# A change to a kernel

A Trainium2 kernel in raw Bass. Each change is traced through the code before it is run; then its result is given, and at the end why.

## The inputs

From the reference program:

~~~python
D_MODEL = 1024
BATCH = 1
SEQ = 256
DEPTH = 1
CHUNK = 64
PLE_DIM = 256
EPS = 1e-6
D_SGU = 1024
SGU_BLOCK = 128
SGU_HEADS = 8
SGU_HEAD_DIM = D_SGU // SGU_HEADS
D_CONV = 1024
CONV_WIDTH = 31
D_POOL = 1024
POOL_WINDOWS = (2, 4, 8, 16)
POOL_GROUPS = len(POOL_WINDOWS)
POOL_GROUP_DIM = D_POOL // POOL_GROUPS
N_BRANCH = 3
D_IN = 2 * D_SGU + 2 * D_CONV + D_POOL + N_BRANCH * D_MODEL
SPLITS = (2 * D_SGU, 2 * D_SGU + 2 * D_CONV, 2 * D_SGU + 2 * D_CONV + D_POOL)
D_FF = -(-8 * D_MODEL // (3 * 256)) * 256
DEPTH_2 = 2
N_MIXERS = 2
N_RET_LAYERS = (DEPTH_2 + 1) // 2
N_MLA_LAYERS = DEPTH_2 // 2
DN_ALPHA = (2.0 * DEPTH_2) ** 0.25
DN_BETA = (8.0 * DEPTH_2) ** -0.25
LN_EPS = 1e-5
ROPE_BASE = 10000.0
RET_HEADS = 4
RET_DK = D_MODEL // RET_HEADS
RET_DV = 2 * RET_DK
RET_HK = RET_HEADS * RET_DK
RET_HV = RET_HEADS * RET_DV
RET_IN = 2 * RET_HK + 2 * RET_HV
RET_CHUNK = 128
MLA_HEADS = 8
MLA_NOPE = 128
MLA_ROPE = 64
MLA_VDIM = 128
MLA_Q_RANK = 384
def setup_inputs(seed=0):
    out = dict(first_inputs(seed))
    for name, value in second_inputs(seed + 1).items():
        if name != "x":
            out[name + "_2"] = value
    return out
def setup_inputs(seed=0):
    import zlib
    import numpy as np
    out = dict(_drawn_inputs(seed))
    spreads = {}
    factors = {'g_sgu_v': 3.093,
     'b_sgu_v': 7.964,
     'b_dw': 3.241,
     'b_conv_ln': 7.104,
     'ret_gn_g_2': 8.0,
     'ret_gn_b_2': 8.0,
     'mla_q_norm_2': 8.0,
     'mla_kv_norm_2': 8.0,
     'peer_u_2': 2.939}
    for name, (base, spread) in spreads.items():
        noise = np.random.default_rng([zlib.crc32(name.encode()), seed]).standard_normal(out[name].shape)
        drawn = base * np.exp(spread * noise) if base else spread * noise
        out[name] = __import__('jax').numpy.asarray(drawn.astype(out[name].dtype))
    for name, factor in factors.items():
        out[name] = (out[name] * factor).astype(out[name].dtype)
    return out
~~~

## The kernel

This version passes the check below. Parts that the changes do not touch are left out, as marked.

~~~python
import math
from contextlib import ExitStack, contextmanager
import concourse.bass as bass
from concourse import mybir
FP32 = mybir.dt.float32
I32 = mybir.dt.int32
U32 = mybir.dt.uint32
ALU = mybir.AluOpType
ACT = mybir.ActivationFunctionType
AX = mybir.AxisListType
P = 128
D = 1024
S = 256
KT = D // P
# ... lines 15 to 17 left out
CONV = 31
PAD = CONV - 1
# ... lines 20 to 46 left out
BANKS = 4
# ... lines 48 to 70 left out
_COLS = [("g_mix_pre", 8), ("w_dw", 8 * CONV), ("b_dw", 8), ("g_conv_ln", 8), ("b_conv_ln", 8), ("s_pool", 8),
# ... lines 72 to 78 left out
NCOL = _n
class Chain:
    def __init__(self, eng, sem, plain=None):
        self.eng, self.sem, self.n, self.i, self.per, self.plain = eng, sem, 0, None, 0, plain
# ... lines 83 to 87 left out
    def link(self, ins):
        self.n += 1
        ins.then_inc(self.sem, 1)
        self.eng.wait_ge(self.sem, self.n if self.i is None else self.n + self.i * self.per)
    def step(self, ins):
        self.n += 1
        ins.then_inc(self.sem, 1)
# ... lines 95 to 97 left out
    def link_alone(self, ins):
        self.link(ins)
        if self.i is not None:
            self.eng.sem_inc(self.plain, 1)
class Turns:
# ... lines 103 to 107 left out
    def leave(self, times):
        assert self.n - self.at == self.per == BANKS
        self.n, self.i = self.at + BANKS * times, None
# ... lines 111 to 116 left out
    def bank(self):
        return self.banks[self.n % BANKS]
    def wait_full(self):
        self.wait(self.full[self.n % BANKS], self.n // BANKS + 1)
# ... lines 121 to 124 left out
    def wait_free(self):
        self.wait(self.free[self.n % BANKS], self.n // BANKS)
    def wait_stored(self, use):
        self.wait(self.free[use % BANKS], use // BANKS + 1)
    def release(self, ins):
        ins.then_inc(self.free[self.n % BANKS], 1)
        self.n += 1
    def filled(self, ins):
        ins.then_inc(self.full[self.n % BANKS], 1)
        self.n += 1
@contextmanager
def repeat(eng, times, *counters):
    with eng.Fori(0, times) as i:
        for c, per in counters:
            c.enter(i, per)
        yield i
    for c, _ in counters:
        c.leave(times)
def build(nc, stream, first_heads, ret_out_held, keys, cols, rows, x_cm, p_cm, sgu_wt, rcnt_in, positions, decay, uv0, uv1, out):
    ctx = ExitStack()
    with ctx:
        def sb(name, shape, dt=FP32):
            return ctx.enter_context(nc.sbuf_tensor(name, shape, dt))
        def sem(name):
            return ctx.enter_context(nc.semaphore(name))
        WR = sb("w_ring", [P, SLOTS, TILES, P])
        CO = sb("channel_vectors", [P, NCOL])
        RO = sb("row_vectors", [P, 2, D])
        IDENT = sb("ident", [P, P])
        ALPHA_I = sb("alpha_ident", [P, P])
        ONES = sb("ones", [P, P])
        X0 = sb("x0", [P, KT, S])
        X1 = sb("x1", [P, KT, S])
        SC = sb("scratch", [P, KT, S])
        QW = sb("first_query_weights", [P, 2, TILES, P])
        AR = sb("arena", [P, 120 * S])
        def region(tile, n, t=S, dt=None):
            a = AR[:, int(tile * S):int(tile * S) + n * t].rearrange("p (k t) -> p k t", t=t)
            return a if dt is None else a.bitcast(dt)
# ... lines 164 to 169 stand in the diff
        PB = region(28.5, 2, ZPAD + S)
        POOLED = region(31, KT)
        POOLMIX = region(39, KT)
        U = region(47, KT)
        VT = region(55, TT, D)
        AIN = region(63, KT)
        GATES = [region(71 + KT * u, 2 * TT, 2 * S) for u in range(3)]
        SPLIT_X, SPLIT_C, SPLIT_P = (region(at, 4 * STEPS, P) for at in (63, 17, 95))
        BRANCHES = [region(at, 2 * TT, 2 * S) for at in (103, 39, 55)]
        MERGED = region(9, KT)
        RC = region(103, 4)
        SG = region(107, 4)
        WS = AR[:, 111 * S:115 * S].rearrange("p (h i) -> p h i", i=P)
        PT = region(115, 2)
        F = region(0, FT)
        MO = region(31, KT)
        PL = region(39, KT)
        SPLIT = region(47, 4 * STEPS, P)
        GA, GB, UA, UB = (AR[:, (63 + 2 * j) * S:(65 + 2 * j) * S] for j in range(4))
        FTM = region(71, TT, 2 * S)
        SPLIT_F = region(75, 2 * FT, P)
        FO = region(97, 2 * TT, 2 * S)
        QK = region(0, 16)
        V = region(16, TT, 2048)
        GTM = region(32, TT, 2048)
        SPLIT_R = region(48, 4 * STEPS, P)
        NORM_G = X0[:, :, :].rearrange("p k t -> p (k t)").rearrange("p (a d) -> p a d", d=D)
        NORM_B = RO
# ... lines 198 to 235 left out
        X1W = X1[:, :, :].rearrange("p k t -> p (k t)").rearrange("p (a b) -> p a b", b=P)
# ... lines 237 to 263 left out
        ACC = [psum(f"acc{i}") for i in range(BANKS)]
        AUX = [psum(f"aux{i}") for i in range(4)]
# ... lines 266 to 270 left out
        def seven_sums(unit, j):
            w = SEVEN_UNITS[unit][2]
            t = QW[:, (SEVEN_STEP0[unit] + j) % 2, :, :].rearrange("p a b -> p (a b)")
            return t[:, 0:2 * w], t[:, 0:w], t[:, w:2 * w], t[:, 1024:1024 + w], t[:, 1536:1536 + w]
        def row(layer, s):
            return s if layer else (2, 3, 4, 5, 7, 0, 1, 6)[s]
        def halves(bank):
            return bank[:, :].rearrange("p (a t) -> p a t", a=2)
        def col(name, k=0, n=1):
            return CO[:, COL[name] + k:COL[name] + k + n]
        w_full = [sem(f"w_full{i}") for i in range(SLOTS)]
        w_free = [sem(f"w_free{i}") for i in range(SLOTS)]
        acc_full = [sem(f"acc_full{i}") for i in range(BANKS)]
        acc_free = [sem(f"acc_free{i}") for i in range(BANKS)]
        act_chain, dve_chain, pool_chain = sem("act_chain"), sem("dve_chain"), sem("pool_chain")
        x_loaded = [sem(f"x_loaded{i}") for i in range(4)]
        cols_loaded, rows_loaded = sem("cols_loaded"), sem("rows_loaded")
        small_loaded, sgu_w_loaded, pos_loaded = sem("small_loaded"), sem("sgu_w_loaded"), sem("pos_loaded")
        decay_loaded = sem("decay_loaded")
        p_loaded = sem("p_loaded")
        ones_ready, ident_ready, pads_ready = sem("ones_ready"), sem("ident_ready"), sem("pads_ready")
        squares_ready = sem("squares_ready")
        folded = sem("folded")
        sums_ready = sem("sums_ready")
        var_ready = sem("var_ready")
        root_ready = sem("root_ready")
# ... lines 297 to 302 stand in the diff
        steps_done, product_ended, banks_read = sem("steps_done"), sem("product_ended"), sem("banks_read")
        silu_done, f_ready, f_turned, f_stored = sem("silu_done"), sem("f_ready"), sem("f_turned"), sem("f_stored")
        f_squared, f_scaled, f_back = sem("f_squared"), sem("f_scaled"), sem("f_back")
        f_added = sem("f_added")
        mix_squared, mix_scaled, mix_back, mix_added = sem("mix_squared"), sem("mix_scaled"), sem("mix_back"), sem("mix_added")
        input_ready = sem("input_ready")
        input_ready_act = sem("input_ready_act")
        spatial_loaded = sem("spatial_loaded")
        heads_gated = sem("heads_gated")
        norm_loaded, g_active, norm_used = sem("norm_loaded"), sem("g_active"), sem("norm_used")
        projected = sem("projected")
        tokens_ready, tokens_gained = sem("tokens_ready"), sem("tokens_gained")
        turned_act, turned_dve = sem("turned_act"), sem("turned_dve")
        held_loaded = sem("held_loaded")
        early_loaded, third_loaded = sem("early_loaded"), sem("third_loaded")
        residual_added = sem("residual_added")
        h_ready_act, h_ready_dve = sem("h_ready_act"), sem("h_ready_dve")
        scaled = sem("scaled")
        gate_half = sem("gate_half")
        pooled_ready = sem("pooled_ready")
        sgu_w_ready = sem("sgu_w_ready")
        mix_ready = sem("mix_ready")
        ple_gated = sem("ple_gated")
        freq_act, freq_dve = sem("freq_act"), sem("freq_dve")
        angles_ready, sines_ready = sem("angles_ready"), sem("sines_ready")
        iota_ready = sem("iota_ready")
# ... lines 329 to 350 left out
        def _(sp):
            for j in (0, 2):
                sp.dma_start(X0[:, 2 * j:2 * j + 2, :], x_cm[:, 2 * j:2 * j + 2, :]).then_inc(x_loaded[j], 16)
# ... lines 354 to 380 left out
        def _(pe):
# ... lines 382 to 395 left out
            def entered(ins, slot):
                if slot is not None:
                    ins.then_inc(w_free[slot], 1)
# ... lines 399 to 463 left out
            def pairs(x, kt, tiles, halves_ready=None, i=None):
                for o in range(tiles):
                    if o % 2 == 0:
                        ring.wait_free()
                    last = output_tile(x, kt, o % 2, i, halves_ready if o == 0 else None)
                    if o % 2 or o == tiles - 1:
                        ring.filled(last)
# ... lines 471 to 489 left out
            def loop(fn, times, *args):
                t0 = t[0]
                with repeat(pe, times, (ring, BANKS)) as i:
# ... lines 493 to 495 left out
            def need_input():
                n["inp"] += 1
                pe.wait_ge(input_ready, n["inp"])
            def need_half(k):
# ... lines 500 to 502 left out
                n["inp_act"] += 1
                pe.wait_ge(input_ready_act, n["inp_act"])
            def need_half_act(k):
                if k % (KT // 2) == 0:
                    need_input_act()
            def stored_by_evacuation(uses=BANKS):
                for u in range(ring.n - uses, ring.n):
                    ring.wait_stored(u)
            def channel_sums(x, kt, half=0, per=None):
                for k in range(kt):
                    if per and k % per == 0:
                        n["squares"] += 1
                        pe.wait_ge(squares_ready, n["squares"])
                    last = nc.tensor.matmul(AUX[3 - half][:, 0:S], ONES[:, :], x[:, k, :],
                                            start=(k == 0), stop=(k == kt - 1))
                last.then_inc(sums_ready, 1)
            def square_sums(x=SC, kt=KT, half=0, per=None):
                channel_sums(x, kt, half, per or kt)
            def folded_sums(half=0):
                n["folded"] += 1
                pe.wait_ge(folded, n["folded"])
                nc.tensor.matmul(AUX[3 - half][:, 0:S], ONES[:, :], SC[:, 0, :], start=True, stop=True)\
                  .then_inc(sums_ready, 1)
            def idle_products(count, bank=AUX[0]):
                for _ in range(count):
                    nc.tensor.matmul(bank[:, 0:P], ONES[:, :], ONES[:, :], start=True, stop=True)
# ... lines 529 to 536 stand in the diff
            token_major(X1, KT, 2)
            pe.wait_ge(pooled_ready, 1)
            for g in range(4):
                pairs(POOLED[:, 2 * g:2 * g + 2, :], 2, 2)
            mixed_uses = ring.n
            def pool_stored(bank):
                ring.wait_stored(mixed_uses - BANKS + (bank - mixed_uses) % BANKS)
            def sums_from(base):
                return lambda j: pe.wait_ge(split_pool, base + j + 1)
            for u in range(3):
                for j in range(STEPS):
                    seven_step(u, j, X1, SPLIT_X, sums_from(0) if u == 0 else None, None,
                               pool_stored if u == 0 and j == 0 else None)
                if u == 1:
                    n["squares"] += 2
                if u < 2:
                    folded_sums()
            for j in range(STEPS):
                seven_step(BRANCH, j, POOLMIX, SPLIT_P, sums_from(STEPS))
            need_input()
            pe.wait_ge(sgu_w_ready, 1)
            for h in range(8):
                if h in (2, 4, 6):
                    pe.wait_ge(banks_read, 7 * BRANCH + 4 + h // 2)
                for b in range(TT):
                    c = (h % 2) * S + b * P
                    last = nc.tensor.matmul(AUX[(h // 2 + 3) % 4][:, c:c + P], VT[:, b, h * P:(h + 1) * P], WS[:, h, :],
# ... lines 564 to 581 left out
            idle_products(10, AUX[3])
# ... lines 583 to 604 left out
            idle_products(24, AUX[3])
# ... lines 606 to 611 left out
            for unit in range(FFN_UNITS):
                for j in range(STEPS):
                    seven_step(FFN_IN + unit, j, X1, SPLIT, (lambda j: pe.wait_ge(x_scaled, j + 1)) if unit == 0 else None,
# ... lines 615 to 623 left out
            pe.wait_ge(p_loaded, 16)
            pe.wait_ge(first_copied, FFN_OUT + 1)
            pe.wait_ge(banks_read, 7 * FFN_OUT + 3)
            pairs(PT, 2, 8)
# ... lines 628 to 633 left out
            pairs(X0, KT, 8, need_x)
# ... lines 635 to 638 left out
            loop(pairs, 2, X1, KT, 8, need_gated)
            qk_uses = ring.n
            def rotated_out(bank):
                ring.wait_stored(qk_uses - BANKS + (bank - qk_uses) % BANKS)
            for u in range(2):
                for j in range(STEPS):
                    seven_step(RET_G + u, j, X1, SPLIT_R, None, 2 * STEPS + FT // 2 if u == 0 else None,
# ... lines 646 to 656 left out
            for u in range(2):
                for j in range(STEPS):
                    seven_step(VALUES + u, j, X1, SPLIT_R, None, None, None,
# ... lines 660 to 695 left out
            def add_residual(c, tt, stop):
                for j in range(4):
                    last = nc.tensor.matmul(AUX[2 * tt + c][:, j * P:(j + 1) * P],
                                            X1[:, 4 * c + j, tt * P:(tt + 1) * P], ALPHA_I[:, :], start=False, stop=stop and j == 3)
# ... lines 700 to 750 left out
            def first_queries(ready):
                ring.wait_free()
                for c in range(2):
                    for k in range(KT):
                        if c == 0:
                            ready(k)
                        last = nc.tensor.matmul(ring.bank()[:, c * P:(c + 1) * P], early_weights(0)[:, 2 * k + c, :],
                                                X0[:, k, 0:P], start=(k == 0), stop=(k == KT - 1))
                ring.filled(last)
            def early_step(head, tt, k):
                if k == 0:
                    ring.wait_free()
                last = nc.tensor.matmul(ring.bank()[:, 0:2 * P], X0[:, k, tt * P:(tt + 1) * P],
# ... lines 764 to 843 left out
            def query_step(layer, u, s):
# ... lines 845 to 853 left out
                last = nc.tensor.matmul(ring.bank()[:, half * S:(half + 1) * S], w[:, 0, :], X0[:, k, :],
# ... lines 855 to 913 left out
            pairs(X1, KT, 6, need_h)
            square_sums(kt=3)
            pairs(X1, KT, 1)
            square_sums(SC[:, 3:5, :], kt=2, half=1)
            need_input()
            pairs(CN, 3, 12)
            t[0] += 4
            need_input()
            pairs(CN[:, 3:5, :], 2, 8)
# ... lines 923 to 981 left out
        def _(pool):
            chain = Chain(pool, pool_chain)
            link = chain.link
            nc.gpsimd.memset(ONES[:, :], 1.0).then_inc(ones_ready, 1)
            nc.gpsimd.memset(PADH[:, :, 0:PAD], 0.0)
# ... lines 987 to 1005 left out
            pool.wait_ge(input_ready, 2)
            for j in range(STEPS):
                split(X1, SPLIT_X, j)
            pool.wait_ge(split_pool, STEPS)
            pool.wait_ge(sgu_w_loaded, 16)
            link(nc.gpsimd.memset(WS[P // 2:P, :, 0:P // 2], 0.0))
            pool.sem_inc(sgu_w_ready, 1)
            pool.wait_ge(small_loaded, 16)
            for u in range(8, 12):
                pool.wait_ge(acc_free[u % BANKS], u // BANKS + 1)
            for g in range(len(WINDOWS)):
# ... lines 1017 to 1023 left out
                link(nc.gpsimd.tensor_tensor(POOLED[:, 2 * g:2 * g + 2, :], src[:, :, ZPAD:ZPAD + S],
                                             RC[:, g:g + 1, :].broadcast_to([P, 2, S]), ALU.mult))
# ... lines 1026 to 1029 left out
            for u in range(20, 24):
                pool.wait_ge(acc_free[u % BANKS], u // BANKS + 1)
# ... lines 1032 to 1054 left out
            pool.wait_ge(input_ready, 4)
# ... lines 1056 to 1074 left out
                        for s in range(TOPK):
                            n = par * TOPK + s
                            pool.wait_ge(slot_free, free0 + n + 1 + i * 2 * TOPK)
                            if par == 0 and layer == 0 and s in (4, 5):
                                pool.wait_ge(rows_left, s - 3)
                            if par == 0 and s == RING - 2:
                                pool.wait_ge(projected, TT * (layer + 1))
                            if par == 0 and layer and s == RING - 1:
                                pool.wait_ge(tokens_ready, 8)
                            if s % 8 == 0:
                                pool.wait_ge(idx_ready, 2 * (layer * UNITS + par) + s // 8 + 1 + i * 4)
                            if not isinstance(i, int):
                                pool.sem_inc(waits_passed, 1)
                            if isinstance(i, int) and n == 2 * TOPK - 1:
                                pool.wait_ge(last_index, layer + 1)
                                halves_of = uv.rearrange("e (h d) -> (e h) d", h=2)
                                gather(s, slice(0, D), halves_of, LAST_I[:, 0:1], gathered[s % RING])
                                gather(s, slice(D, 2 * D), halves_of, LAST_I[:, 1:2], last_half)
                            else:
                                gather(s, slice(0, 2 * D), uv, EIDX[:, par, s:s + 1], gathered[s % RING])
                with pool.Fori(0, UNITS // 2 - 1) as i:
                    gathers(i)
                gathers(UNITS // 2 - 1)
        @block.scalar
        def _(act):
            chain = Chain(act, act_chain)
# ... lines 1101 to 1113 stand in the diff
            def evacuate_tm(func, dst):
                ring.wait_full_alone()
                ring.release(nc.scalar.activation(dst, ring.bank()[:, :], func))
            def root(x, times=1):
                for _ in range(times):
                    n["roots"] += 1
                    act.wait_ge(var_ready, n["roots"])
                    nc.scalar.activation(x[:, :], x[:, :], ACT.Sqrt).then_inc(root_ready, 1)
            def square(dst, src):
                n["centred"] += 1
                act.wait_ge(centred, n["centred"])
                nc.scalar.activation(dst, src, ACT.Square).then_inc(squares_ready, 1)
            def square_halves(src):
                for k in (0, KT // 2):
                    square(SC[:, k:k + KT // 2, :], src[:, k:k + KT // 2, :])
            def gain_bias(dst, src, g, b, func=ACT.Identity):
                for half in range(2):
                    n["scaled"] += 1
                    act.wait_ge(scaled, n["scaled"])
                    for k in range(half * KT // 2, (half + 1) * KT // 2):
                        last = nc.scalar.activation(dst[:, k, :], src[:, k, :], func, bias=col(b, k), scale=col(g, k))
                    last.then_inc(input_ready_act, 1)
            for j in range(4):
                act.wait_ge(x_loaded[j], 16)
# ... lines 1138 to 1148 stand in the diff
            for s in range(4):
                evacuate(ACT.Gelu_apprx_tanh, U[:, 2 * s:2 * s + 2, :])
            for c in range(2):
                for tt in range(TT):
                    evacuate_tm(ACT.Gelu_apprx_tanh, VT[:, tt, c * 512:(c + 1) * 512])
            for s in range(4):
                ring.wait_full()
                act.wait_ge(cols_loaded, 16)
                nc.scalar.activation(POOLMIX[:, 2 * s, :], ring.bank()[:, 0:S], ACT.Copy, scale=col("s_pool", 2 * s))
                ring.release(nc.scalar.activation(POOLMIX[:, 2 * s + 1, :], ring.bank()[:, S:2 * S], ACT.Copy,
                                                  scale=col("s_pool", 2 * s + 1)))
            def copy_first(unit):
                u1 = seven_results(unit)[0]
                act.wait_ge(product_ended, 5 * unit + 1)
                nc.scalar.activation(u1, SEVEN[1][:, 0:SEVEN_UNITS[unit][2]], ACT.Copy).then_inc(first_copied, 1)
            def gates(u):
                copy_first(u)
                for tt, c, read in PARTS:
                    act.wait_ge(banks_read, 7 * u + read)
                    x = GATES[u][:, 2 * tt + c, :]
                    nc.scalar.activation(x, x, ACT.Sigmoid).then_inc(gated, 1)
            gates(0)
            square_halves(CV)
            act.dma_start(SPATIAL, rows[2].partition_broadcast(P)).then_inc(spatial_loaded, 16)
            root(RT)
            gates(1)
            root(RS)
# ... lines 1176 to 1192 left out
            for s in range(4):
                act.wait_ge(mix_added, s + 1)
                nc.scalar.activation(X1[:, 2 * s, :], X0[:, 2 * s, :], ACT.Copy, scale=col("g_ffn_pre", 2 * s))
                nc.scalar.activation(X1[:, 2 * s + 1, :], X0[:, 2 * s + 1, :], ACT.Copy,
                                     scale=col("g_ffn_pre", 2 * s + 1)).then_inc(x_scaled, 1)
                nc.scalar.activation(SC[:, 2 * s:2 * s + 2, :], X0[:, 2 * s:2 * s + 2, :], ACT.Square)\
# ... lines 1199 to 1216 left out
            act.dma_start(POSI[:, 0, :], positions.partition_broadcast(P)).then_inc(pos_loaded, 16)
            act.dma_start(DC[:, 0, :], decay.partition_broadcast(P)).then_inc(decay_loaded, 16)
            for s in range(4):
                evacuate(ACT.Copy, PL[:, 2 * s:2 * s + 2, :])
            for s in range(4):
# ... lines 1222 to 1224 left out
                ring.release(nc.scalar.activation(SG[:, 2 * (s % 2):2 * (s % 2) + 2, :], halves(ring.bank()), ACT.Sigmoid))
# ... lines 1226 to 1230 left out
            act.dma_start(NORM_B[:, :, :], rows[11:13].partition_broadcast(P)).then_inc(norm_loaded, 16)
            act.dma_start(NORM_G, rows[9:11].partition_broadcast(P)).then_inc(norm_loaded, 16)
# ... lines 1233 to 1253 left out
            act.dma_start(RO[:, :, :], rows[3:5].partition_broadcast(P)).then_inc(rows_loaded, 16)
# ... lines 1255 to 1275 left out
            def peer(layer):
                def store_queries(head):
                    evacuate(ACT.Copy, QT[:, :, :])
                def store_early(head, tt):
                    ring.wait_full_alone()
                    ring.release(nc.scalar.activation(QTM, ring.bank()[:, 0:2 * P], ACT.Copy))
                def store_turned(head, tt):
                    ring.wait_full_alone()
                    ring.release(nc.scalar.activation(QT[:, :, tt * P:(tt + 1) * P],
                                                      ring.bank()[:, 0:2 * P].rearrange("p (c t) -> p c t", c=2), ACT.Copy))
                def store_tile_scores(head, tt):
                    ring.wait_full()
                    ring.release(nc.scalar.activation(
# ... lines 1289 to 1292 left out
                def store_scores(head):
                    ring.wait_full()
                    ring.release(nc.scalar.activation(
# ... lines 1296 to 1299 left out
                def store_tokens(tt, half):
                    ring.wait_full_alone()
                    ring.release(nc.scalar.activation(X0[:, 4 * half:4 * half + 4, tt * P:(tt + 1) * P],
# ... lines 1303 to 1320 left out
                for k in range(KT // 2):
                    last = nc.scalar.activation(X0[:, k, 0:P], ring.bank()[:, k * P:(k + 1) * P], ACT.Identity,
                                                bias=col("mix_b", KT * layer + k), scale=col("mix_g", KT * layer + k))
                    if k < KT // 2 - 1:
                        last.then_inc(turned_act, 1)
                ring.release(last)
# ... lines 1327 to 1364 left out
                with repeat(act, HEADS // 2 - 1, (chain, 2 * TOPK)) as i:
# ... lines 1366 to 1380 left out
                if layer == 0:
                    for head in range(2):
                        act.dma_start(QW[:, head, :, :], first_heads[EARLY + head]).then_inc(early_loaded, 16)
                    act.dma_start(RO[:, :, :], rows[7:9].partition_broadcast(P)).then_inc(rows_loaded, 16)
            def store_output(tt, half):
                ring.wait_full()
                for j in range(4):
                    k = 4 * half + j
                    last = nc.scalar.activation(X1[:, k, tt * P:(tt + 1) * P], ring.bank()[:, j * P:(j + 1) * P],
                                                ACT.Identity, bias=col("ffn_b0", k), scale=col("ffn_g0", k))
                    if tt and j < 3:
                        last.then_inc(h_ready_act, 1)
                ring.release(last)
# ... lines 1394 to 1407 left out
            root(RS)
            ring.wait_full()
            ring.release(nc.scalar.activation(CC[:, 6, :], ring.bank()[:, 0:S], ACT.Copy))
            root(RS)
# ... lines 1412 to 1432 left out
            for e in range(MLA_HEADS + 3):
# ... lines 1434 to 1441 left out
                if e == MLA_HEADS + 1:
                    act.dma_start(MIX1, rows[5:7].partition_broadcast(P)).then_inc(rows_loaded, 16)
# ... lines 1444 to 1448 left out
        def _(dve):
            chain = Chain(dve, dve_chain, waits_passed)
            link, link_alone = chain.link, chain.link_alone
# ... lines 1452 to 1454 left out
            def wide(a, k=KT):
                return a[:, None, :].broadcast_to([P, k, S])
# ... lines 1457 to 1459 left out
            def rooted(dst, ins):
                n["roots"] += 1
                ins.then_inc(var_ready, 1)
                dve.wait_ge(root_ready, n["roots"])
                link(v.reciprocal(dst, dst))
            def rstd(half, width, eps):
                sums_done()
                rooted(RS[:, :], v.tensor_scalar(RS[:, :], AUX[3 - half][:, 0:S], 1.0 / width, eps,
                                                 ALU.mult, ALU.add))
            def rms_apply(dst, src, g, k0, k1, g0=0):
                for k in range(k0, k1):
                    last = v.scalar_tensor_tensor(dst[:, k, :], src[:, k, :], col(g, k - g0), RS[:, :], ALU.mult, ALU.mult)
                return last
            def fold(src, signal=True):
                link(v.tensor_tensor(SC[:, 0:4, :], src[:, 0:4, :], src[:, 4:8, :], ALU.add))
                link(v.tensor_tensor(SC[:, 0:2, :], SC[:, 0:2, :], SC[:, 2:4, :], ALU.add))
                v.tensor_tensor(SC[:, 0, :], SC[:, 0, :], SC[:, 1, :], ALU.add).then_inc(folded, 1)
            def centre(x):
                sums_done()
                link(v.tensor_scalar(MU[:, :], AUX[3][:, 0:S], 1.0 / D, None, ALU.mult))
                for k in (0, KT // 2):
                    half = x[:, k:k + KT // 2, :]
                    v.tensor_tensor(half, half, wide(MU, KT // 2), ALU.subtract).then_inc(centred, 1)
            def layer_scale(x, eps):
                rstd(0, D, eps)
                for k in (0, KT // 2):
                    half = x[:, k:k + KT // 2, :]
                    v.tensor_tensor(half, half, wide(RS, KT // 2), ALU.mult).then_inc(scaled, 1)
# ... lines 1488 to 1496 stand in the diff
                b, at = b + j * tiles // TILES, j * tiles % TILES
                dve.wait_ge(w_full[b % SLOTS], 16 * (b // SLOTS + 1))
                if step >= 2:
                    dve.wait_ge(steps_done, step - 1)
                x = WR[:, b % SLOTS, at:at + tiles, :].rearrange("p a b -> p (a b)")
                t13, t1, _, t2, t4 = seven_sums(unit, j)
                link(v.tensor_tensor(t13, x[:, w:3 * w], x[:, 0:2 * w], ALU.subtract))
                link(v.tensor_tensor(t2, x[:, 2 * w:3 * w], t1, ALU.subtract))
                v.tensor_tensor(t4, x[:, 3 * w:4 * w], t2, ALU.subtract).then_inc(combined, 1)
            def add_products(unit, ga, gb, ua, ub):
                w = SEVEN_UNITS[unit][2]
                e, r = 5 * unit, 7 * unit
                b = {q: bank[:, 0:w] for q, bank in SEVEN.items()}
                u1, u2, u3, u4 = seven_results(unit)
                dve.wait_ge(product_ended, e + 1)
                dve.wait_ge(first_copied, unit + 1)
                v.tensor_tensor(u2, u1, b[6], ALU.add).then_inc(banks_read, 1)
                dve.wait_ge(product_ended, e + 2)
                v.tensor_tensor(ga, u1, b[2], ALU.add).then_inc(banks_read, 1)
                dve.wait_ge(product_ended, e + 3)
                dve.wait_ge(banks_read, r + 1)
                v.tensor_tensor(u3, u2, b[7], ALU.add).then_inc(banks_read, 1)
                dve.wait_ge(product_ended, e + 4)
                v.tensor_tensor(u4, u2, b[5], ALU.add).then_inc(banks_read, 1)
                dve.wait_ge(banks_read, r + 3)
                v.tensor_tensor(ub, u3, b[5], ALU.add).then_inc(banks_read, 1)
                dve.wait_ge(product_ended, e + 5)
                v.tensor_tensor(gb, u3, b[4], ALU.add).then_inc(banks_read, 1)
                dve.wait_ge(steps_done, SEVEN_STEP0[unit + 1])
                dve.wait_ge(banks_read, r + 4)
                v.tensor_tensor(ua, u4, b[3], ALU.add).then_inc(banks_read, 1)
            def taps(j, between={}):
                for k in range(CONV):
                    if k in between:
                        chain.wait_back(0)
                        combine(0, between[k])
                    for c in range(2):
                        at = PADH[:, j + c, k:k + S]
                        w = CO[:, bass.ds((j + c) * CONV + (COL["w_dw"] + k), 1)]
                        if k == 0:
                            chain.step(v.tensor_scalar(CV[:, j + c, :], at, w, CO[:, bass.ds(j + (COL["b_dw"] + c), 1)],
                                                       ALU.mult, ALU.add))
                        else:
                            chain.wait_back(1)
# ... lines 1541 to 1551 stand in the diff
                taps(i * 2)
            taps(4)
            taps(6, {8: 0, 16: 1, 24: 2})
            combine(0, 3)
            def norm_values(tt):
                for c in range(2):
                    last = v.bn_stats(BN[:, c, :], VT[:, tt, c * 512:(c + 1) * 512])
                    if c:
                        link(last)
                link(v.bn_aggr(MV[:, :], BN[:, :, :]))
                rooted(RT[:, :], v.tensor_scalar(RT[:, :], MV[:, 1:2], EPS, None, ALU.add))
                link(v.tensor_scalar(VT[:, tt, :], VT[:, tt, :], MV[:, 0:1], RT[:, 0:1], ALU.subtract, ALU.mult))
                link(v.tensor_tensor(VT[:, tt, :], VT[:, tt, :], RO[:, 0, :], ALU.mult))
                last = v.tensor_tensor(VT[:, tt, :], VT[:, tt, :], RO[:, 1, :], ALU.add)
                link(last) if tt == 0 else last.then_inc(input_ready, 1)
            def add_gates(u):
                add_products(u, *(GATES[u][:, 2 * tt + c, :] for c in range(2) for tt in range(TT)))
            def add_branch(u):
                add_products(BRANCH + u, *(BRANCHES[u][:, 2 * tt + c, :] for c in range(2) for tt in range(TT)))
            fold(CV)
            ring.n += 8
            dve.wait_ge(rows_loaded, 16)
            for u in range(ring.n, ring.n + 4):
                ring.wait_stored(u)
            ring.n += 4 + 4
            combine(1, 0)
# ... lines 1578 to 1633 left out
            def split_x(j):
                dve.wait_ge(x_scaled, j + 1)
                split(X1, SPLIT, j)
# ... lines 1637 to 1655 left out
            def add_turned(s, g, back, added):
                dve.wait_ge(back, s + 1)
                for k in (2 * s, 2 * s + 1):
                    last = v.scalar_tensor_tensor(X0[:, k, :], AUX[s][:, (k % 2) * S:(k % 2 + 1) * S], col(g, k),
                                                  X0[:, k, :], ALU.mult, ALU.add)
# ... lines 1661 to 1712 left out
            def angles(f):
# ... lines 1714 to 1716 left out
                link(v.tensor_scalar(ANG, POSF, col(("freq_ret", "freq_mla")[f]), None, ALU.mult))
# ... lines 1718 to 1728 left out
            for s in range(4):
# ... lines 1730 to 1732 left out
                sg = SG[:, 2 * (s % 2):2 * (s % 2) + 2, :]
                t = PL[:, 2 * s:2 * s + 2, :]
                link(v.tensor_tensor(t, t, sg, ALU.mult))
                link(v.tensor_tensor(X1[:, 2 * s:2 * s + 2, :], X0[:, 2 * s:2 * s + 2, :], t, ALU.add))
# ... lines 1737 to 1739 left out
            dve.sem_inc(input_ready, 1)
            for j in range(STEPS):
                split(X1, SPLIT_R, j)
# ... lines 1743 to 1765 left out
            for s in range(2 * BANKS):
# ... lines 1767 to 1769 left out
                ring.release(rotate(halves(ring.bank()), 0))
# ... lines 1771 to 1775 left out
            dve.sem_inc(input_ready, 1)
# ... lines 1777 to 1830 left out
            def peer(layer):
# ... lines 1832 to 1835 left out
                def settle(i):
                    chain.wait_back(0)
                    if i is not None:
                        dve.sem_inc(waits_passed, 1)
                def piece(p, unit, i):
                    par = unit % 2
                    if p == 0:
                        at = SCO[:, 2 * unit:2 * unit + 2, :] if i is None else SCO[:, bass.ds(2 * unit + i * 4, 2), :]
                        chain.step(v.tensor_copy(SK, at))
                    elif p == 1:
                        settle(i)
                        v.max(M16[:, 0, 0:8], SK[:, 0, :])
                        chain.step(v.max(M16[:, 1, 0:8], SK[:, 1, :]))
# ... lines 1849 to 1852 left out
                    elif p == 3:
                        v.match_replace(SL[:, 0, :], M16[:, 0, 0:8], SK[:, 0, :], LOWEST)
                        chain.step(v.match_replace(SL[:, 1, :], M16[:, 1, 0:8], SK[:, 1, :], LOWEST))
                    elif p == 4:
                        settle(i)
                        v.max(M16[:, 0, 8:16], SL[:, 0, :])
                        chain.step(v.max(M16[:, 1, 8:16], SL[:, 1, :]))
                    elif p == 5:
# ... lines 1861 to 1863 left out
                        chain.step(v.tensor_tensor(CA[:, 0, :].rearrange("p (a b) -> p a b", b=TOPK),
                                                   M16[:, 0, :][:, :, None].broadcast_to([P, TOPK, TOPK]),
                                                   M16[:, 1, :][:, None, :].broadcast_to([P, TOPK, TOPK]), ALU.add))
                    elif p == 6:
                        settle(i)
                        chain.step(v.max(T16[:, 0:8], CA[:, 0, :]))
                    elif p == 7:
                        settle(i)
                        v.max_index(P16[:, 0:8], T16[:, 0:8], CA[:, 0, :])
                        chain.step(v.match_replace(CB[:, 0, :], T16[:, 0:8], CA[:, 0, :], LOWEST))
                    elif p == 8:
                        settle(i)
                        v.max(T16[:, 8:16], CB[:, 0, :])
                        chain.step(v.tensor_copy(IF16[:, :, :], I16[:, :, :]))
                    elif p == 9:
                        settle(i)
                        v.max_index(P16[:, 8:16], T16[:, 8:16], CB[:, 0, :])
                        chain.step(v.tensor_scalar(NM[:, :], T16[:, 0:1], -1.0, None, ALU.mult))
                    elif p == 10:
# ... lines 1883 to 1885 left out
                        chain.step(v.tensor_scalar(AB[:, 1, :], P16[:, :], 15, None, ALU.bitwise_and))
                    elif p == 11:
                        settle(i)
                        chain.step(v.tensor_copy(ABF[:, :, :], AB[:, :, :]))
                    elif p == 12:
                        settle(i)
                        chain.step(v.tensor_tensor(
# ... lines 1893 to 1895 left out
                    elif p == 13:
                        settle(i)
                        oh = OH[:, :, :].rearrange("p c (k a) -> p c k a", a=TOPK)
                        chain.step(v.tensor_tensor(
                            oh, oh, IF16[:, :, :][:, :, None, :].broadcast_to([P, 2, TOPK, TOPK]), ALU.mult))
                    elif p == 14:
# ... lines 1902 to 1904 left out
                        chain.step(v.reciprocal(ES[:, par:par + 1], ES[:, par:par + 1]))
# ... lines 1906 to 1940 left out
                def first_search():
                    link(v.tensor_copy(SK, ring.bank()[:, 0:2 * NKEYS].rearrange("p (c n) -> p c n", c=2)))
                    dve.sem_inc(acc_free[ring.n % BANKS], 1)
# ... lines 1944 to 1949 left out
                    chain.step(last)
# ... lines 1951 to 1963 left out
                    chain.step(last)
# ... lines 1965 to 1996 left out
                def output_piece(p, tt):
                    if p == 0:
                        if layer:
                            dve.wait_ge(rows_loaded, 64)
# ... lines 2001 to 2003 left out
                    else:
                        norm_piece(p, tt, RO if layer else None, tokens_normed)
                def statistics(tt, first_half, all_there):
# ... lines 2007 to 2010 left out
                    chain.step(v.bn_stats(BN[:, 1, :], AUX[2 * tt + 1][:, :]))
                def norm_piece(p, tt, vectors, done):
                    if p == 1:
                        chain.wait_back(0)
# ... lines 2015 to 2017 left out
                    elif p == 2:
                        if vectors is not None:
# ... lines 2020 to 2023 left out
                            chain.step(last)
                    elif p == 3:
                        dve.wait_ge(root_ready, n["roots"])
                        chain.step(v.reciprocal(RT[:, :], RT[:, :]))
                    else:
                        c = p - 4
                        chain.wait_back(0)
# ... lines 2031 to 2037 left out
                def mixer_norm(tt):
                    statistics(tt, None if tt else (lambda: dve.wait_ge(half_projected, layer + 1)),
                               lambda: dve.wait_ge(projected, TT * layer + tt + 1))
                    for p in range(1, 6):
                        norm_piece(p, tt, (MIX1 if layer else RO) if tt else None, tokens_ready)
                dve.wait_ge(rows_loaded, 32 + 32 * layer)
                mixer_norm(0)
                ring.wait_full()
                for k in range(KT // 2, KT):
                    j = k - KT // 2
                    last = v.tensor_scalar(X0[:, k, 0:P], ring.bank()[:, j * P:(j + 1) * P], col("mix_g", KT * layer + k),
                                           col("mix_b", KT * layer + k), ALU.mult, ALU.add)
                    if j < KT // 2 - 1:
                        last.then_inc(turned_dve, 1)
                ring.release(last)
                ring.wait_stored(ring.n - 1)
                dve.sem_inc(turned_dve, 1)
                vectors = MIX1 if layer else RO
# ... lines 2056 to 2077 left out
                with repeat(dve, HEADS // 2 - 1, (chain, 2 * PIECE_STEPS)) as i:
# ... lines 2079 to 2081 left out
                with repeat(dve, HEADS // 2 - 1, (chain, 2 * PIECE_STEPS)) as i:
# ... lines 2083 to 2093 left out
            for k in range(KT // 2, KT):
                j = k - KT // 2
                last = v.tensor_scalar(X1[:, k, P:2 * P], ring.bank()[:, j * P:(j + 1) * P], col("ffn_g0", k),
                                       col("ffn_b0", k), ALU.mult, ALU.add)
                if j < 3:
                    last.then_inc(h_ready_dve, 1)
            ring.release(last)
# ... lines 2101 to 2107 left out
            link(rms_apply(CN, CC, "q_norm", 0, 3))
            dve.sem_inc(input_ready, 1)
            ring.wait_stored(c_uses + 2)
            rstd(1, 256, LN_EPS)
            link(rms_apply(CN, CC, "kv_norm", 3, 5, 3))
            dve.sem_inc(input_ready, 1)
# ... lines 2114 to 2121 left out
            link(v.scalar_tensor_tensor(KR[:, 0, :], RB[:, 0, :], col("sign"), RA[:, 0, :], ALU.mult, ALU.add))
            for q in range(2):
                v.tensor_scalar(KRM[:, q, :], KR[:, 0, :], col("half", q), None, ALU.mult)
# ... lines 2125 to 2155 left out
def _sevens(kt, first, second):
    return [(2 * j + k, n) for j in range(kt // 2) for k, cols in ((0, first), (0, second), (1, second), (1, first))
            for n in cols]
def _layout(inputs):
# ... lines 2160 to 2223 left out
    cols = {
        "g_mix_pre": chan(f("g_mix_pre")[0]),
        "w_dw": f("w_dw")[0, :, 0, :].reshape(CONV, KT, P).transpose(2, 1, 0).reshape(P, -1),
# ... lines 2227 to 2237 left out
    cols = np.concatenate([cols[name] for name, _ in _COLS], axis=1)
    rows = np.stack([f("g_sgu_v")[0], f("b_sgu_v")[0], f("b_sgu_s")[0].reshape(-1), f("ln_mix_g_2")[0],
# ... lines 2240 to 2244 left out
    return {
        "stream": stream, "first_heads": first_heads, "ret_out_held": ret_out_held,
        "keys": f("peer_sub_keys_2").reshape(2, 2 * HEADS, NKEYS, P).transpose(0, 3, 1, 2), "cols": cols, "rows": rows, "x_cm": cm(f("x")[0]), "p_cm": cm(f("p")[0, 0]),
        "sgu_wt": f("w_sgu_s")[0].transpose(2, 0, 1),
# ... lines 2249 to 2253 left out
def kernel(**inputs):
# ... lines 2255 to 2261 left out
    build(nc, ap["stream"], ap["first_heads"], ap["ret_out_held"], ap["keys"], ap["cols"], ap["rows"], ap["x_cm"], ap["p_cm"], ap["sgu_wt"], ap["rcnt"],
          ap["positions"], ap["decay"], ap["uv0"], ap["uv1"], out)
    return run(nc, [arrays], core_ids=[0]).results[0]["out"]
~~~

## The check

Each version is built for the chip and then run in the instruction-level simulator with its race detector on. The run must end, and the outputs must be finite and agree with the reference within bounds. A version can fail by a data race, a semaphore race, a deadlock, NaN or inf, wrong values, a read of memory that it has not written, or a refusal by the build. The simulator fills memory that was never written with NaN and refuses most reads of bytes that still belong to an earlier tile.

## Change 1, to the kernel above

~~~diff
--- before.py
+++ after.py
@@ -164,6 +164,7 @@
         RS, MU, QTM = (region(117 + j, 1)[:, 0, :] for j in range(3))
         PADH = region(0, KT, PAD + S)
         SPATIAL = AR[:, 0:D]
+        XG = region(79, KT)
         CV = region(9, KT)
         PADZ = region(17, KT, ZPAD + S)
         PA = region(26, 2, ZPAD + S)
@@ -297,6 +298,7 @@
         centred = sem("centred")
         x_scaled, split_ready, combined = sem("x_scaled"), sem("split_ready"), sem("combined")
         first_copied = sem("first_copied")
+        x_weighed, first_gate = sem("x_weighed"), sem("first_gate")
         split_pool, gated = sem("split_pool"), sem("gated")
         mix_read, part_merged, merged_dve = sem("mix_read"), sem("part_merged"), sem("merged_dve")
         merged_turned, merged_stored = sem("merged_turned"), sem("merged_stored")
@@ -529,8 +531,11 @@
             pe.wait_ge(ones_ready, 1)
             idle_products(10)
             square_sums(per=2)
-            idle_products(10)
-            pairs(X1, KT, 8, need_half)
+            def need_weighed(k):
+                if k % 2 == 0:
+                    pe.wait_ge(x_weighed, k // 2 + 1)
+            pairs(XG, KT, 2, need_weighed)
+            pairs(X1, KT, 6, need_half)
             pairs(X1, KT, 8)
             pairs(X1, KT, 8)
             pairs(X1, KT, 8)
@@ -1101,13 +1106,9 @@
             link = chain.link
             ring = Turns(act, acc_full, acc_free, ACC, waits_passed)
             n = dict(centred=0, scaled=0, roots=0)
+            act.dma_start(CO[:, :], cols).then_inc(cols_loaded, 16)
             for j in (1, 3):
                 act.dma_start(X0[:, 2 * j:2 * j + 2, :], x_cm[:, 2 * j:2 * j + 2, :]).then_inc(x_loaded[j], 16)
-            act.dma_start(CO[:, :], cols).then_inc(cols_loaded, 16)
-            act.dma_start(RO[:, 0:2, :], rows[0:2].partition_broadcast(P)).then_inc(rows_loaded, 16)
-            act.dma_start(RC, rcnt_in.partition_broadcast(P)).then_inc(small_loaded, 16)
-            act.dma_start(WS, sgu_wt).then_inc(sgu_w_loaded, 16)
-            act.dma_start(PT, p_cm).then_inc(p_loaded, 16)
             def evacuate(func, dst, scale=1.0):
                 ring.wait_full_alone()
                 ring.release(nc.scalar.activation(dst, halves(ring.bank()), func, scale=scale))
@@ -1138,11 +1139,19 @@
                 nc.scalar.activation(SC[:, 2 * j:2 * j + 2, :], X0[:, 2 * j:2 * j + 2, :], ACT.Square)\
                   .then_inc(squares_ready, 1)
             root(RS)
-            with repeat(act, 2, (ring, BANKS)):
-                for s in range(BANKS):
+            act.dma_start(RC, rcnt_in.partition_broadcast(P)).then_inc(small_loaded, 16)
+            act.dma_start(WS, sgu_wt).then_inc(sgu_w_loaded, 16)
+            act.dma_start(RO[:, 0:2, :], rows[0:2].partition_broadcast(P)).then_inc(rows_loaded, 16)
+            act.dma_start(PT, p_cm).then_inc(p_loaded, 16)
+            for u in range(2 * BANKS):
+                s = u % BANKS
+                if u == 0:
+                    act.wait_ge(first_gate, 1)
+                    nc.scalar.activation(SG[:, s, :], SG[:, s, :], ACT.Sigmoid).then_inc(gate_half, 1)
+                else:
                     ring.wait_full()
                     nc.scalar.activation(SG[:, s, :], ring.bank()[:, S:2 * S], ACT.Sigmoid).then_inc(gate_half, 1)
-                    ring.n += 1
+                ring.n += 1
             act.wait_ge(pads_ready, 1)
             for s in range(4):
                 evacuate(ACT.Copy, PADZ[:, 2 * s:2 * s + 2, ZPAD:ZPAD + S])
@@ -1488,9 +1497,14 @@
             dve.wait_ge(cols_loaded, 16)
             for j in range(4):
                 dve.wait_ge(x_loaded[j], 16)
+                v.tensor_scalar(XG[:, 2 * j, :], X0[:, 2 * j, :], col("g_mix_pre", 2 * j), None, ALU.mult)
+                v.tensor_scalar(XG[:, 2 * j + 1, :], X0[:, 2 * j + 1, :], col("g_mix_pre", 2 * j + 1), None, ALU.mult)\
+                 .then_inc(x_weighed, 1)
+            dve.wait_ge(x_weighed, 4)
             rstd(0, D, EPS)
             for k in (0, KT // 2):
-                rms_apply(X1, X0, "g_mix_pre", k, k + KT // 2).then_inc(input_ready, 1)
+                v.tensor_tensor(X1[:, k:k + KT // 2, :], XG[:, k:k + KT // 2, :], wide(RS, KT // 2), ALU.mult)\
+                 .then_inc(input_ready, 1)
             def combine(unit, j):
                 b, _, w = SEVEN_UNITS[unit]
                 step, tiles = SEVEN_STEP0[unit] + j, w // 32
@@ -1541,11 +1555,18 @@
                             chain.step(v.scalar_tensor_tensor(CV[:, j + c, :], at, w, CV[:, j + c, :], ALU.mult, ALU.add))
                 chain.wait_back(0)
             dve.wait_ge(pads_ready, 1)
-            with repeat(dve, 2, (ring, BANKS), (chain, 2 * CONV)) as i:
+            for i in range(2):
                 for s in range(BANKS):
                     ring.wait_full()
+                    h = PADH[:, s + i * BANKS, PAD:PAD + S]
+                    if i == 0 and s == 0:
+                        v.tensor_tensor(SG[:, 0, :], ring.bank()[:, S:2 * S], RS[:, :], ALU.mult).then_inc(first_gate, 1)
+                        link(v.tensor_tensor(h, ring.bank()[:, 0:S], RS[:, :], ALU.mult))
+                        dve.wait_ge(gate_half, 1)
+                        ring.release(v.tensor_tensor(h, h, SG[:, 0, :], ALU.mult))
+                        continue
                     dve.wait_ge(gate_half, s + 1 + i * BANKS)
-                    ins = v.tensor_tensor(PADH[:, s + i * BANKS, PAD:PAD + S], ring.bank()[:, 0:S], SG[:, s, :], ALU.mult)
+                    ins = v.tensor_tensor(h, ring.bank()[:, 0:S], SG[:, s, :], ALU.mult)
                     ring.release(ins)
                 for u in range(ring.n - BANKS, ring.n):
                     ring.wait_stored(u)
~~~

### Trace

1. Hunks in order.
 - `XG = region(79, KT)`: a new arena view over tiles 79 to 86.
 - Semaphores `x_weighed` and `first_gate` are added.
 - PE: the second `idle_products(10)` goes. `pairs(X1, KT, 8, need_half)` becomes `pairs(XG, KT, 2, need_weighed)` plus `pairs(X1, KT, 6, need_half)`.
 - ACT DMAs: `CO` now goes first; `RC`, `WS`, `RO`, `PT` move behind `root(RS)`.
 - ACT gate loop: unrolled to 8 trips; trip 0 waits on `first_gate` and applies the sigmoid to `SG[:, 0, :]` in place.
 - DVE input: writes `XG = X0 * g_mix_pre`, then `X1 = XG * RS`.
 - DVE GLU loop: unrolled, with a special form for `i == 0 and s == 0`.

2. Space and aliasing of `XG`. The arena has 120 tiles and `XG` ends at 87, so it is in bounds. `GATES` starts at 71, 79 and 87, so `XG` is exactly `GATES[1]`. The other printed early tensors lie elsewhere: PADH 0 to 8.94, CV 9 to 17, U 47, VT 55, SPLIT_X 63, SG 107, WS 111, PT 115, RS 117. Can `GATES[1]` be written while `XG` is still read? ACT's `copy_first(1)` waits for `product_ended >= 6`, which PE raises after unit 1. PE issues unit 1 after the `XG` matmuls and after four X1 passes that wait on `input_ready`. DVE's reads of `XG` end before that `input_ready`, so ACT's write is ordered behind both readers. DVE's own `add_gates(1)` comes later in its stream and also waits on `product_ended`. That closes the aliasing. Early memsets in the omitted Pool lines cannot be checked.

3. Writes before reads of `XG`. DVE waits `cols_loaded >= 16`, then `x_loaded[j] >= 16` for each j. It writes tiles 2j and 2j+1, with `x_weighed` on the second. PE at k=0 waits for 1, at k=2 for 2, at k=6 for 4. Does the increment on tile 2j+1 cover tile 2j? The Trainium skill calls the DVE queue one in-order, strict-FIFO queue, and a held op only starts later, so 2j precedes 2j+1; ACT's `X1[:, 2 * s, :]` pair before `x_scaled` has the same form. DVE itself waits `x_weighed >= 4` before reading `XG` back, and all four increments are its own. Operands are SBUF fp32 with a [P, 1] scalar, which is legal.

4. X1. `rstd` ends in `link(v.reciprocal(dst, dst))`, so RS is finished before `wide(RS, KT // 2)` reads it. Each half is [P, 4, 256] on all three operands. `input_ready` still gets exactly 2 increments. Pool's `wait_ge(input_ready, 2)` and later counts stay valid. The value is X0·g·RS, as before.

5. PE counts. `pairs(XG, KT, 2)` fills use 0 (columns 0:S and S:2S of bank 0). `pairs(X1, KT, 6)` fills uses 1, 2 and 3. Total output tiles are 2+6=8 and the ring total is 4, as before. An even split keeps `o % 2` on the same halves. `need_half` is called only for o == 0, so it still consumes two increments of `input_ready`. `halves_ready` is passed in the same position; the body of `output_tile` is left out, but it receives k as it did for `need_half`.

6. Can PE and DVE wait on each other here? PE issues `square_sums` before the XG pair. DVE raises `x_weighed` 1 to 4 before `rstd` waits for the sums. PE then runs the XG pair and waits for `input_ready`, which needs only RS and XG. ACT's `root(RS)` needs `var_ready` from DVE and nothing from the moved loads. No cycle appears.
 Bank use: DVE reads AUX[3] while PE writes ACC[0]; these are different banks. The removed idle products carried no wait.

7. Moved loads. `CO` first on ACT only helps `cols_loaded`. `RC`, `WS`, `RO`, `PT` each keep their semaphore, and printed readers wait: Pool on `small_loaded` and `sgu_w_loaded`, DVE on `rows_loaded >= 16`, PE on `p_loaded`. Is `rows_loaded` still one transfer at value 16? The next on it is far later in ACT's stream. Destinations 103 to 106, 111 to 116 and `RO` have no printed earlier user.

8. First GLU trip on DVE. `ring.wait_full()` waits full[0] >= 1. The op `SG[:, 0, :] = bank[:, S:2S] * RS` has one PSUM input and raises `first_gate`. Then `h = bank[:, 0:S] * RS` is linked. DVE waits `gate_half >= 1`, multiplies h by SG[0], and releases bank 0.
 On ACT, u=0 waits `first_gate >= 1`, which orders the in-place sigmoid after DVE's write. It reads no PSUM, so there is no collision with DVE's second read of bank 0. Both bank reads have completed before the release: the first through `first_gate` and then `gate_half`, the second through the link. The arithmetic is (v·RS)·sigmoid(g·RS), the original value, since RS depends only on the token column.

9. ACT's remaining trips. u=0 skips `wait_full` but adds 1 to `ring.n`, so u=1 waits full[1] >= 1, u=3 full[3] >= 1, u=4 full[0] >= 2, and u=7 full[3] >= 2. Does u=4 overwrite `SG[:, 0, :]` too early? full[0] = 2 needs PE to refill bank 0, which needs free[0] >= 1, raised by the multiply that reads SG[0]. The order holds. For u=1, PE fills bank 1 and only ACT reads it first; DVE waits `gate_half >= 2`. At the last trip DVE waits s+1+i·4 = 8, and ACT has given 8.

10. DVE counters after unrolling. `release` runs on all 8 uses, including the `continue` path. At i=0 the stored waits run over u=0 to 3 with free >= 1, at i=1 over 4 to 7 with free >= 2. `ring.n` leaves at 8, as the loop of 2×4 left it. The chain previously gained 2·62 by `leave`. Now it gains 1 for the link plus 124 real steps, and every wait uses the running `self.n` with `self.i` None. Is `taps(i * 2)` legal with a Python integer? `taps(4)` and `taps(6, ...)` already use one. PADH tiles 0 to 3 for i=0 are complete by the stored waits before taps reads 0 and 1; at i=1 it reads 2 and 3.

11. PADH and RS hazards. `pads_ready` is still waited for before the first h write. RS is rewritten only by later DVE `rstd` calls, after the gate ops were waited for. Sigmoid and the SG slice keep [P, 256] shapes. `waits_passed` has no printed waiter.

12. Weighing. No race, missed count, cycle or value error was found. The riskiest new access is the in-place sigmoid on `SG[:, 0, :]` between two DVE ops; `act.wait_ge(first_gate, 1)` and `dve.wait_ge(gate_half, 1)` close it. The `XG` / `GATES[1]` overlay is next, closed by the waits on `product_ended`. The remaining risk is in omitted lines. The forecast is a pass.

Verdict before the run: it passes the check (chance of passing: 88 in 100).

### Result

The version passed the check. It also gave the right result on a Trainium2 chip.

## Why change 1 passed

A near version failed with a data race:

~~~text
RaceCondition: Single-core race (core 0)
WRITE(arena) without proper synchronization with prior op READ(arena) which is DVE instruction #15, but this WRITE is only synchronized with DVE instructions through #14.
Prior Instruction I-7427 : DVE TensorTensor wait:S[gate_half]>=1 out=[dt.float32@arena_set+30:[[30720, 128], [1, 256]]] in=[dt.float32@arena_set+30:[[30720, 128], [1, 256]], dt.float32@arena_set+27392:[[30720, 128], [1, 256]]] op=AluOpType.mult  update:S[dve_chain]++1
[cut]
~~~

From that version to this one:

~~~diff
--- before.py
+++ after.py
@@ -1562,8 +1562,7 @@
                     if i == 0 and s == 0:
                         v.tensor_tensor(SG[:, 0, :], ring.bank()[:, S:2 * S], RS[:, :], ALU.mult).then_inc(first_gate, 1)
-                        ring.release(v.tensor_tensor(h, ring.bank()[:, 0:S], RS[:, :], ALU.mult))
-                        ring.wait_stored(ring.n - 1)
+                        link(v.tensor_tensor(h, ring.bank()[:, 0:S], RS[:, :], ALU.mult))
                         dve.wait_ge(gate_half, 1)
-                        link(v.tensor_tensor(h, h, SG[:, 0, :], ALU.mult))
+                        ring.release(v.tensor_tensor(h, h, SG[:, 0, :], ALU.mult))
                         continue
                     dve.wait_ge(gate_half, s + 1 + i * BANKS)
~~~

The easiest place to break is the in-place gate `SG[:, 0, :]`. ACT reuses that slot at u=4, where `ring.wait_full()` asks for the second fill of bank 0. The code makes that fill depend on `acc_free` of bank 0 reaching 1. In this version that increment comes from `ring.release(v.tensor_tensor(h, h, SG[:, 0, :], ALU.mult))`, so the last read of the slot has finished before PE may refill the bank and ACT may overwrite the gate.

The near version released the bank on the earlier `ring.bank()[:, 0:S]` multiply and put only `link` on the gate multiply. PE could then refill bank 0, and ACT could pass its wait while DVE was still reading the slot. The message names that read: a DVE TensorTensor after `gate_half`>=1, reading `arena_set+27392`, which is 107 × 256, the start of `SG`, and updating `dve_chain`. The writer is not named. It is likely ACT's sigmoid at u=4, ordered only through DVE #14, the multiply that carried the release.

The deciding rule comes from the code and the message: in this loop a bank's release also frees the SG slot paired with it, so it must not come before the last reader of both has finished. The early PSUM read in `h` is still covered, since `link` waits for it before the release.

The trace in hindsight. The forecast was right. Step 9 decided it: full[0] = 2 needs free[0] >= 1, "raised by the multiply that reads SG[0]". The near version fails at exactly that edge. Step 12 instead named only `first_gate` and `gate_half` as closing the slot; these order the first sigmoid, not its reuse. Step 11 is false in "RS is rewritten only by later DVE `rstd` calls": ACT's `root(RS)` rewrites it too, after `var_ready`. Step 2 is false in "product_ended >= 6, which PE raises after unit 1": with five per unit, 6 is unit 1's first increment; the order still holds. Step 2 is also loose in "four X1 passes that wait on `input_ready`": only `pairs(X1, KT, 6, need_half)` waits on it, and the other three follow in PE's order. Steps 2, 5 and 7 leaned on left-out bodies (`seven_results`, `output_tile`, Pool's early lines); the pass settles these doubts for this version.

To carry over. When a scratch slot is reused under a PSUM bank's full/free handshake and its last reader moves to a later instruction, check that the bank's release waits for that last reader to finish and not only for the last PSUM read.
